# A change to a kernel

A Trainium2 kernel in raw Bass. Each change is traced through the code before it is run; then its result is given, and at the end why.

## The inputs

From the reference program:

~~~python
D_MODEL = 1024
BATCH = 1
SEQ = 2048
DEPTH = 1
DEC_BATCH = 8
DEC_SEQ = 16
PAST_LEN = 512
CHUNK = 64
D_MIX = 2 * D_MODEL
D_SSM = D_MIX // 2
SSD_HEAD_DIM = 64
N_SSD_HEADS = D_SSM // SSD_HEAD_DIM
N_SSD_GROUPS = 2
D_STATE = 128
CONV_W = 4
CONV_DIM = D_SSM + 2 * N_SSD_GROUPS * D_STATE
D_ATT = D_MIX - D_SSM
ATT_HEAD_DIM = 128
N_ATT_HEADS = D_ATT // ATT_HEAD_DIM
N_KV_HEADS = 2
IDX_HEADS = 8
IDX_DIM = 64
TOPK_MAX = 256
Q_BLOCK = 128
ALPHA = (2.0 * DEPTH) ** 0.25
BETA = (8.0 * DEPTH) ** -0.25
LN_EPS = 1e-5
RMS_EPS = 1e-5
SPLITS = (D_SSM,
          CONV_DIM,
          N_SSD_HEADS,
          N_ATT_HEADS * ATT_HEAD_DIM,
          N_KV_HEADS * ATT_HEAD_DIM,
          N_KV_HEADS * ATT_HEAD_DIM,
          D_ATT,
          IDX_HEADS * IDX_DIM,
          IDX_DIM,
          IDX_HEADS)
D_IN = sum(SPLITS)
kernel_name = 'hybrid_ssd_dsa_streaming_step'
F32 = jnp.float32
_drawn_inputs = setup_inputs
def setup_inputs(seed: int = 0) -> dict:
    key = jax.random.key(seed)
    ks = jax.random.split(key, 18)
    nrm = jax.random.normal
    dt0 = jnp.exp(jax.random.uniform(ks[9], (N_SSD_HEADS,), minval=math.log(1e-3), maxval=math.log(1e-1)))
    return {
        'x_prompt': nrm(ks[0], (BATCH, SEQ, D_MODEL), F32),
        'x_sample': nrm(ks[1], (DEC_BATCH, DEC_SEQ, D_MODEL), F32),
        'cache_k': nrm(ks[2], (DEC_BATCH, PAST_LEN, N_KV_HEADS, ATT_HEAD_DIM), F32),
        'cache_v': nrm(ks[3], (DEC_BATCH, PAST_LEN, N_KV_HEADS, ATT_HEAD_DIM), F32),
        'cache_kidx': nrm(ks[4], (DEC_BATCH, PAST_LEN, IDX_DIM), F32),
        'state_ssm': 0.1 * nrm(ks[5], (DEC_BATCH, N_SSD_HEADS, SSD_HEAD_DIM, D_STATE), F32),
        'state_conv': nrm(ks[6], (DEC_BATCH, CONV_W - 1, CONV_DIM), F32),
        'w_in': nrm(ks[7], (D_MODEL, D_IN), F32) * D_MODEL ** -0.5,
        'conv_w': nrm(ks[8], (CONV_W, CONV_DIM), F32) * CONV_W ** -0.5,
        'conv_b': 0.01 * nrm(ks[10], (CONV_DIM,), F32),
        'dt_bias': dt0 + jnp.log(-jnp.expm1(-dt0)),
        'a_log': jnp.log(jax.random.uniform(ks[11], (N_SSD_HEADS,), minval=1.0, maxval=16.0)),
        'd_skip': 1.0 + 0.1 * nrm(ks[12], (N_SSD_HEADS,), F32),
        'ssd_norm_w': 1.0 + 0.1 * nrm(ks[13], (D_SSM,), F32),
        'w_out': nrm(ks[14], (D_MIX, D_MODEL), F32) * (D_MIX ** -0.5) * BETA,
        'ln_g': 1.0 + 0.1 * nrm(ks[15], (D_MODEL,), F32),
        'ln_b': 0.01 * nrm(ks[16], (D_MODEL,), F32),
    }
def setup_inputs(seed=0):
    import zlib
    import numpy as np
    out = dict(_drawn_inputs(seed))
    spreads = {}
    factors = {'conv_b': 3.419, 'd_skip': 2.823, 'ln_b': 5.74}
    for name, (base, spread) in spreads.items():
        noise = np.random.default_rng([zlib.crc32(name.encode()), seed]).standard_normal(out[name].shape)
        drawn = base * np.exp(spread * noise) if base else spread * noise
        out[name] = __import__('jax').numpy.asarray(drawn.astype(out[name].dtype))
    for name, factor in factors.items():
        out[name] = (out[name] * factor).astype(out[name].dtype)
    return out
~~~

## The kernel

This version passes the check below. Parts that the changes do not touch are left out, as marked.

~~~python
from contextlib import ExitStack
import numpy as np
import concourse.bass as bass
from concourse import mybir
from concourse.alu_op_type import AluOpType as ALU
F32 = mybir.dt.float32
BF16 = mybir.dt.bfloat16
I32 = mybir.dt.int32
F32R = mybir.dt.float32r
ACT = mybir.ActivationFunctionType
P = 128
D = 1024
SEQ = 2048
NB, NT = 8, 16
PAST = 512
CHUNK = 64
# ... lines 17 to 19 left out
AH, HD, KVG = 8, 128, 2
IH, ID = 8, 64
TOPK = 256
# ... lines 23 to 25 left out
SLOPES = [2.0 ** (-8.0 * h / AH) for h in range(1, AH + 1)]
EPS = 1e-5
BIG = 1e30
# ... lines 29 to 32 left out
TOK = SEQ + P
# ... lines 34 to 38 left out
SEL0 = TOPK // P
SEL = [ST] + list(range(SEL0, TILES))
def keys_of(t):
    return LS if t == ST else P * (t + 1)
# ... lines 43 to 58 left out
def conv_tile(dve, v, rp, rs, acc, par, last3, conv, n):
    wgt = [par[:, NB * 3 + j:NB * 3 + j + 1] for j in range(4)]
    bias = par[:, NB * 3 + 4:NB * 3 + 5]
# ... lines 62 to 72 left out
    v.tensor_copy(last3[:, 0:3], rp[:, SEQ:]).then_inc(conv, 1)
    v.tensor_copy(last3[:, 3:].rearrange("p (b j) -> p b j", j=3), rs[:, :, NT:]).then_inc(conv, 1)
def wait(eng, sem, value):
    if value > 0:
        eng.wait_ge(sem, value)
SBUF_END = 229344
class Build:
    def __init__(self, nc, ins, outs):
# ... lines 81 to 92 left out
        self.featT = nc.dram_tensor("featT", [22, P, TOK], F32).ap()
# ... lines 94 to 115 left out
    def sem(name):
        s = ctx.enter_context(nc.semaphore(name))
        ctx.callback(nc.gpsimd.sem_clear, s)
        return s
    return sem
def stage_index(nc, b):
    with ExitStack() as ctx:
        sem = semaphores(nc, ctx)
        PS, S = b.PS, b.S
# ... lines 125 to 218 left out
        with nc.Block() as block:
            @block.sync
            def _(sp):
                sp.dma_start(b.ident[:, :], b.ins["c_ident"]).then_inc(c_in, 16)
# ... lines 223 to 227 left out
                for half in range(2):
                    kk = slice(4 * half, 4 * half + 4)
                    for d, c, n in ((0, C_QI, 4 * P), (4 * P, C_KI, ID), (4 * P + ID, C_DT, H),
                                    (4 * P + ID + H, C_WI, IH)):
                        sp.dma_start(raw[:, kk, d:d + n], b.w_cols(c, n)[:, kk, :]).then_inc(raw_in[half], 16)
# ... lines 233 to 278 left out
            def _(pe):
                mm = nc.tensor.matmul
# ... lines 281 to 363 left out
            def _(act):
                cp = nc.scalar.copy
                def turn(t):
# ... lines 367 to 375 left out
                    if t == 3:
                        for half in range(2):
                            act.wait_ge(raw_in[half], 64)
                            cp(wp[0][:, 4 * half:4 * half + 4, :], raw[:, 4 * half:4 * half + 4, :]).then_inc(w_hi, 1)
# ... lines 380 to 415 left out
            def _(dve):
                v = nc.vector
                def turn(t):
# ... lines 419 to 425 left out
                    if t == 3:
                        for half in range(2):
                            kk = slice(4 * half, 4 * half + 4)
                            dve.wait_ge(w_hi, half + 1)
                            v.tensor_tensor(wp[1][:, kk, :], raw[:, kk, :], wp[0][:, kk, :], ALU.subtract
                                            ).then_inc(w_lo, 1)
                def done(c, f):
                    n, w = 5 * c + f, CUTS[c][1]
                    if f < 4:
                        for r in range(2):
                            q, other = slice(r * ID, (r + 1) * ID), slice((1 - r) * ID, (2 - r) * ID)
                            dve.wait_ge(q_hi, 2 * (4 * c + f) + r + 1)
                            v.tensor_tensor(qs[other, c % 2, 2 * f + r, 0:w], PS[q, 2 + n % 2, 0:w],
                                            qs[q, c % 2, 2 * f + r, 0:w], ALU.subtract).then_inc(q_lo, 1)
# ... lines 440 to 446 left out
                def back(j):
# ... lines 448 to 455 left out
                    v.tensor_scalar(b.wi[:, ts, :], b.dw[:, ts, H:], IH ** -0.5, None, ALU.mult).then_inc(wi_done, 1)
# ... lines 457 to 490 left out
def stage_project(nc, b):
    with ExitStack() as ctx:
        sem = semaphores(nc, ctx)
        PS, S = b.PS, b.S
# ... lines 495 to 577 left out
        SUM = [SEL.index(t) for t in range(TILES - 1, 9, -1)]
# ... lines 579 to 581 left out
        PASSES, PASS_US = 33, 19.0
# ... lines 583 to 602 left out
        with nc.Block() as block:
            @block.sync
            def _(sp):
# ... lines 606 to 615 left out
                def load_tokens(f):
                    sp.dma_start(rp[:, f % 2, 3:], b.featT[f, :, 0:SEQ]).then_inc(tok_in[f % 2], 16)
                    sp.dma_start(rs[:, f % 2, :, 3:], b.featT[f, :, SEQ:].rearrange("p (b t) -> p b t", b=NB)
                                 ).then_inc(tok_in[f % 2], 16)
                def store_masks(tiles, signal):
                    for t in tiles:
                        sp.wait_ge(sel, 2 + 5 * (SEL.index(t) + 1))
                        sp.dma_start(b.masks[:, SOFF[t]:SOFF[t] + keys_of(t)], mask_at(t)).then_inc(signal, 16)
# ... lines 624 to 690 left out
            def _(act):
                def high(blk):
                    if blk < NBLK:
                        if blk >= 2:
                            act.wait_ge(proj, used[blk - 2])
                        for kh in range(2):
                            act.wait_ge(raw_in[kh], 16 * (blk + 1))
                            nc.scalar.copy(wp[0][:, blk % 2, 4 * kh:4 * kh + 4, :], raw[:, kh]).then_inc(w_hi, 1)
# ... lines 699 to 708 left out
                ac(sp_e[:], sp_e[:], ACT.Exp, scale=-1.0).then_inc(pre_a, 1)
# ... lines 710 to 715 left out
                for blk in range(NBLK):
                    while r < used[blk]:
# ... lines 718 to 720 left out
                        for q in range(q, q + sums_before[r]):
                            j, rows = SUM[q % len(SUM)], (junk, tie)[q % 2]
                            L, into = keys_of(SEL[j]), above if q // len(SUM) == PASSES - 1 else count
                            act.wait_ge(compared, q + 1)
                            ac(rows[:, 0:L], rows[:, 0:L], ACT.Copy, accum_out=into[:, j:j + 1]).then_inc(summed, 1)
# ... lines 726 to 770 left out
            def _(dve):
# ... lines 772 to 775 left out
                def counts(n, against, op, into):
# ... lines 777 to 783 left out
                    def direct(i):
                        q, j = n * len(DIRECT) + i, DIRECT[i]
                        L = keys_of(SEL[j])
# ... lines 787 to 798 left out
                v.tensor_tensor(dt, dt, dtb[:, :].unsqueeze(1).to_broadcast([P, NTL, H]), ALU.add).then_inc(pre_v, 1)
                dve.wait_ge(pre_a, 2)
                v.tensor_scalar(sp_u[:], sp_e[:], 1.0, None, ALU.add).then_inc(pre_v, 1)
                dve.wait_ge(pre_v, 2)
                v.tensor_scalar(sp_d[:], sp_u[:], -1.0, 1e-12, ALU.add, ALU.max).then_inc(pre_v, 1)
# ... lines 804 to 807 left out
                v.tensor_tensor(sp_l[:], sp_l[:], sp_d[:], ALU.mult).then_inc(pre_v, 1)
                v.tensor_scalar(sp_u[:], sp_u[:], 1.0, None, ALU.is_equal).then_inc(pre_v, 1)
                dve.wait_ge(pre_v, 6)
                v.tensor_tensor(sp_l[:], sp_l[:], sp_u[:], ALU.add).then_inc(pre_v, 1)
                dve.wait_ge(pre_v, 7)
                v.tensor_tensor(sp_l[:], sp_l[:], sp_e[:], ALU.mult).then_inc(pre_v, 1)
                dve.wait_ge(pre_v, 8)
                v.scalar_tensor_tensor(dt, dt, 0.0, sp_l[:], ALU.max, ALU.add).then_inc(pre_v, 1)
                dve.wait_ge(pre_v, 9)
                dve.wait_ge(pre_a, 4)
                v.scalar_tensor_tensor(b.a[:], dt, -1.0, aneg[:, :].unsqueeze(1).to_broadcast([P, NTL, H]),
                                       ALU.mult, ALU.mult).then_inc(pre_v, 1)
# ... lines 820 to 847 left out
                v.tensor_tensor(room[:, :], want[:, :], above[:, :], ALU.subtract).then_inc(sel, 1)
                n = 2
                for j in range(NSEL):
                    L = keys_of(SEL[j])
                    th = candf[:, j:j + 1]
                    dve.wait_ge(sel, n)
                    v.tensor_scalar(tie[:, 0:L], tile_scores(j), th, None, ALU.is_equal).then_inc(sel, 1)
                    dve.wait_ge(sel, n + 1)
                    v.tensor_tensor_scan(rank[:, 0:L], tie[:, 0:L], tie[:, 0:L], 0.0, ALU.add, ALU.max)
                    v.tensor_scalar(junk[:, 0:L], tile_scores(j), th, None, ALU.is_ge).then_inc(sel, 1)
                    dve.wait_ge(sel, n + 2)
                    v.tensor_tensor(rank[:, 0:L], rank[:, 0:L], tie[:, 0:L], ALU.mult).then_inc(sel, 1)
                    dve.wait_ge(sel, n + 3)
                    v.scalar_tensor_tensor(tie[:, 0:L], rank[:, 0:L], room[:, j:j + 1], junk[:, 0:L],
                                           ALU.is_le, ALU.mult).then_inc(sel, 1)
                    dve.wait_ge(sel, n + 4)
                    v.tensor_scalar(mask_at(SEL[j]), tie[:, 0:L], BIG, -BIG, ALU.mult, ALU.add).then_inc(sel, 1)
# ... lines 865 to 877 left out
class Attend:
    def __init__(self, b):
        m = b.map("attend", b.s_at)
        self.kp = [m("kh", [P, KVG, SEQ], F32R), m("kl", [P, KVG, SEQ], F32R)]
        self.vp = [m("vh", [P, TILES, KVG * HD], F32R), m("vl", [P, TILES, KVG * HD], F32R)]
        self.lg = m("lg", [P, 8, SEQ])
        self.pt = [m("pth", [P, 3, 4, P], F32R), m("ptl", [P, 3, 4, P], F32R)]
        self.qraw_at = m.end
        self.qraw = m("qraw", [P, AH // KVG, P])
        self.qp = [m("qh", [P, 2, AH // KVG, P], F32R), m("ql", [P, 2, AH // KVG, P], F32R)]
        self.za_at = m.end
        self.za, self.att = m("za", [P, 2, AH // KVG * HD]), m("att", [P, 2, AH // KVG * HD])
        self.oT = m("oT", [P, 512])
        self.bias_at = m.end
        self.bias = m("bias", [P, 2, SEQ])
        self.ndist = m("ndist", [P, SEQ])
        self.far_raw = b.map("attend_raw", m.end)("far", [P, SEQ])
# ... lines 895 to 901 stand in the diff
    def k_first(self, g):
        return self.bias[:, 1, 1024 + 512 * g:1536 + 512 * g]
    def v_first(self, i):
        return self.bias[:, 0, 1024 + 512 * i:1536 + 512 * i].rearrange("p (t c) -> p t c", c=KVG * HD)
def stage_ssd(nc, b):
    with ExitStack() as ctx:
        sem = semaphores(nc, ctx)
        sb = b.map("ssd", b.work)
        PS = b.PS
# ... lines 911 to 929 left out
        identb, laterb = sb("identb", [P, P], BF16), sb("laterb", [P, 2, P], BF16)
# ... lines 931 to 962 left out
        fin_turned, fin_out, out_st = sem("fin_turned"), sem("fin_out"), sem("out_st")
        pad = sem("pad")
        s_turned, s_out = sem("s_turned"), sem("s_out")
# ... lines 966 to 974 stand in the diff
            return slice(order[p] * P, (order[p] + 1) * P)
        def bc(ap, n):
            return ap.unsqueeze(2).to_broadcast([P, ap.shape[1], n])
        def heads(ap):
            return ap.rearrange("p (h c) -> p h c", c=HP)
        with nc.Block() as block:
            @block.sync
            def _(sp):
# ... lines 983 to 992 left out
                load_state(0)
                for dst, src in ((later, "c_later"), (all_, "c_all"), (seq, "c_seq")):
                    sp.dma_start(dst[:], b.ins[src]).then_inc(c_in, 16)
# ... lines 996 to 1012 stand in the diff
                    load_state(k)
                for p in range(1, 3):
                    load_x(p)
                for i in range(3):
# ... lines 1017 to 1022 left out
                for p in range(NTL):
# ... lines 1024 to 1029 left out
                    if 2 <= p < 10:
                        q = p - 2
                        sp.wait_ge(new_done, 8 * (q + 1))
                        sp.dma_start(b.ssm_s.rearrange("b (q r) p n -> (r p) q b n", r=2)[:, q], sn[:, q]
# ... lines 1034 to 1043 stand in the diff
                             fin.rearrange("p (q n) -> p q n", n=NS)).then_inc(out_st, 16)
                sp.wait_ge(out_st, 16 * 9)
                sp.wait_ge(l_st, 16 * 6)
# ... lines 1047 to 1050 left out
            def _(pe):
                mm = nc.tensor.matmul
                def head(p):
# ... lines 1054 to 1056 left out
                    mm(PS[:, 6, 0:H], upto[:, v, :], a[:, t, :], start=True, stop=True)
                    mm(PS[:, 6, H:2 * H], all_[:, v, :], a[:, t, :], start=True, stop=True)
                    for gr in range(2):
                        mm(PS[:, 6, P + gr * P:2 * P + gr * P], b.BC[:, gr, cols], b.BC[:, 2 + gr, cols],
# ... lines 1061 to 1084 left out
                mm(PS[:, 4, 0:P], a3[:, ST, :], upto[:, 1, :], start=True, stop=True).then_inc(at_ready, 1)
# ... lines 1086 to 1141 left out
                for p in range(NTL):
# ... lines 1143 to 1165 left out
                    if p:
# ... lines 1167 to 1169 left out
                        for gr in range(2):
                            last = mm(PS[:, 4 + gr, :], btok[:, p % 2, gr, :], xw[:, gr * 512:(gr + 1) * 512],
# ... lines 1172 to 1175 left out
                        cumulated(p + 2, 0)
                pe.wait_ge(s_new, TILES + 1)
                for q in range(8):
# ... lines 1179 to 1189 stand in the diff
                ac = nc.scalar.activation
                def factors(p):
                    act.wait_ge(cum_out, p + 1)
# ... lines 1193 to 1200 left out
                    nc.scalar.copy(btok[:, p % 2], PS[:, 7, 0:2 * NS].rearrange("p (g n) -> p g n", g=2)
# ... lines 1202 to 1225 left out
                for i in range(3):
                    act.wait_ge(l_turned, i + 1)
                    nc.scalar.copy(ends[:, i, :], PS[0:27, 5 + i, :]).then_inc(l_out, 1)
                act.wait_ge(bs_turned, 1)
                nc.scalar.copy(btok_s[:], PS[:, 5, 0:2 * NS].rearrange("p (g n) -> p g n", g=2)).then_inc(bs_out, 1)
# ... lines 1231 to 1243 left out
                for p in range(NTL):
                    if p + 1 < NTL:
                        decays(p + 1)
                    if p:
                        squares(p - 1)
                    if p + 2 < NTL:
# ... lines 1250 to 1260 stand in the diff
                v = nc.vector
                v.memset(a3, 0.0).then_inc(a_zero, 1)
                dve.wait_ge(a_zero, 1)
# ... lines 1264 to 1267 left out
                v.tensor_copy(identb[:, :], b.ident[:, :]).then_inc(picked, 1)
                v.tensor_tensor(pick1[:, :], b.ident[:, 0:H], b.ident[:, 64:64 + H], ALU.add).then_inc(picked, 1)
                dve.wait_ge(picked, 2)
                v.tensor_tensor(pick1[:, :], pick1[:, :], b.ident[:, 96:96 + H], ALU.add).then_inc(picked, 1)
                dve.wait_ge(picked, 3)
                v.tensor_copy(pick[:], pick1[:, :].unsqueeze(2).to_broadcast([P, H, P])).then_inc(picked, 1)
                def parts(pairs, n):
                    for sums, r, l in pairs:
                        v.tensor_copy(r, sums).then_inc(split, 1)
                    for i, (sums, r, l) in enumerate(pairs):
                        dve.wait_ge(split, n + i + 1)
                        v.tensor_tensor(l[64:P], sums[64:P], r[64:P], ALU.subtract).then_inc(split, 1)
                def finer(cols, n):
# ... lines 1281 to 1283 left out
                    v.tensor_tensor(rest[96:P, cols], rest[96:P, cols], rows3[96:P, cols], ALU.subtract).then_inc(split, 1)
# ... lines 1285 to 1306 left out
                def segments(t, gr):
# ... lines 1308 to 1310 left out
                    v.tensor_tensor(seg[:, t % 2, gr], PS[:, 0:2, :].rearrange("p a (h c) -> p (a h) c", c=P),
                                    bc(neg[:, t % 3, 8 * gr:8 * gr + 8], P), ALU.add).then_inc(seg_done, 1)
                def weigh(t, gr):
                    dve.wait_ge(dec_ready, 2 * t + gr + 1)
                    v.tensor_tensor(seg[:, t % 2, gr], seg[:, t % 2, gr],
                                    PS[:, 6, P + gr * P:2 * P + gr * P].unsqueeze(1).to_broadcast([P, 8, P]),
                                    ALU.mult).then_inc(m_ready, 1)
# ... lines 1318 to 1324 left out
                for p in range(NTL):
# ... lines 1326 to 1332 left out
                    v.tensor_tensor(heads(g[:, s, :]), heads(PS[:, 4:6, :].rearrange("p a c -> p (a c)")),
                                    bc(ex[:, p % 3, H:2 * H], HP), ALU.mult).then_inc(yo_used, 1)
# ... lines 1335 to 1340 left out
                    v.tensor_tensor(g[:, s, :], g[:, s, :], PS[:, 2:4, :].rearrange("p a c -> p (a c)"), ALU.add
                                    ).then_inc(y_used, 1)
                    if 1 <= p <= 8:
# ... lines 1344 to 1346 left out
                        for k in range(NB):
                            v.scalar_tensor_tensor(sn[:, q, k, :], sn[:, q, k, :], decS[:, q, k:k + 1],
                                                   PS[:, k // 4, (k % 4) * NS:(k % 4 + 1) * NS],
                                                   ALU.mult, ALU.add).then_inc(new_done, 1)
                    if p:
                        dve.wait_ge(st_ready, p)
                        dve.wait_ge(s_scaled, p)
                        v.tensor_tensor(St[:, :], St[:, :], PS[:, 4:6, :].rearrange("p a c -> p (a c)"), ALU.add
# ... lines 1355 to 1388 stand in the diff
                gp.memset(cpad[:], 0.0).then_inc(pad, 1)
                pool.wait_ge(pad, 1)
                for gr in range(2):
                    for k in range(NB):
                        last = gp.tensor_copy(cpad[:, gr, k, k * NT:(k + 1) * NT],
                                              b.BC[:, 2 + gr, SEQ + k * NT:SEQ + (k + 1) * NT])
                    last.then_inc(pad, 1)
                gp.tensor_copy(heads(aexp[:, :]), bc(a[:, ST, :], HP)).then_inc(pad, 1)
                pool.wait_ge(bs_out, 1)
                pool.wait_ge(c_in, 16 * 3)
                for gr in range(2):
                    gp.tensor_tensor(bseq[:, gr], btok_s[:, gr, :].unsqueeze(1).to_broadcast([P, NB, NS]),
                                     seq[:, :].unsqueeze(2).to_broadcast([P, NB, NS]), ALU.mult).then_inc(pad, 1)
                for p in range(NTL):
# ... lines 1403 to 1406 left out
                    gp.tensor_tensor(heads(dst[:, :]), heads(x[:, p % 3, :]), bc(ex[:, p % 3, 0:H], HP), ALU.mult
                                     ).then_inc(signal, 1)
                    if p:
                        pool.wait_ge(yo_ready, p + 1)
                        pool.wait_ge(s_new, p)
                        gp.tensor_tensor(heads(St[:, :]), heads(St[:, :]), bc(ex[:, p % 3, 2 * H:3 * H], HP), ALU.mult
                                         ).then_inc(s_scaled, 1)
                    pool.wait_ge(sk_ready, p + 1)
                    pool.wait_ge(y_used, p + 1)
                    gp.tensor_tensor(g[:, p % 2, :], g[:, p % 2, :], skip[:, p % 2, :], ALU.add).then_inc(y_skip, 1)
# ... lines 1417 to 1428 stand in the diff
        PS = b.PS
        at1 = b.attend
        kp, vp, lg, pt, qraw, qp = at1.kp, at1.vp, at1.lg, at1.pt, at1.qraw, at1.qp
        za, att, oT, bias, ndist, mask, mask01 = at1.za, at1.att, at1.oT, at1.bias, at1.ndist, at1.mask, at1.mask01
        mx, nm, rs, ri = at1.mx, at1.nm, at1.rs, at1.ri
        NSLOT = 8
        PT_BANK = (4, 5, 7)
        GH = AH // KVG
        biased, v1_hi, v1_lo, root = sem("biased"), sem("v1_hi"), sem("v1_lo"), sem("root")
        mask_in = [sem("mask_in0"), sem("mask_in1")]
# ... lines 1439 to 1441 left out
        lg_ready, lg_used, nm_ready, p_ready = sem("lg_ready"), sem("lg_used"), sem("nm_ready"), sem("p_ready")
# ... lines 1443 to 1449 left out
        half0, block0 = [0], [0]
# ... lines 1451 to 1573 left out
        with nc.Block() as block:
            @block.sync
            def _(sp):
                def load_kv(j):
                    for g in range(KVG):
                        sp.dma_start(lg[:, g, 512 * j:512 * (j + 1)], b.featT[20 + g, :, 512 * j:512 * (j + 1)]
                                     ).then_inc(kv_in[j], 16)
                    for i in range(2):
                        sp.dma_start(v_raw(j, i),
                                     b.v_p[(4 * j + 2 * i) * P:(4 * j + 2 * i + 2) * P, :].rearrange(
# ... lines 1584 to 1590 stand in the diff
                    t, g = n // KVG, n % KVG
                    wait(sp, q_lo, n - 2)
                    sp.dma_start(qraw[:], b.featT[12 + GH * g:12 + GH * (g + 1), :, t * P:(t + 1) * P].rearrange(
# ... lines 1594 to 1609 left out
                def load_keys(s):
                    wait(sp, s_k_turned, KVG * (s - 1))
                    sp.dma_start(kin[:, s % 2], b.ins["cache_k"][s].rearrange("(k p) g d -> p k (g d)", p=P)
                                 ).then_inc(s_k_in[s % 2], 16)
                def load_values(s):
                    wait(sp, s_v_lo, s - 1)
                    sp.dma_start(vraw[:, s % 2, 0:NKB - 1, :],
                                 b.ins["cache_v"][s].rearrange("(k p) g d -> p k (g d)", p=P)
                                 ).then_inc(s_v_in[s % 2], 16)
                    sp.dma_start(vraw[0:NT, s % 2, NKB - 1, :], b.v_s[s * NT:(s + 1) * NT, :]
                                 ).then_inc(s_v_in[s % 2], 16)
# ... lines 1621 to 1634 left out
                def load_first():
                    sp.wait_ge(lg_used, half0[-1])
                    sp.wait_ge(pt_ready, block0[NU - 1])
                    load_keys(0)
                    sp.dma_start(sq[:], b.featT[12:20, :, SEQ:TOK].rearrange("h p c -> p h c")).then_inc(s_q_in, 16)
# ... lines 1640 to 1720 left out
                sp.wait_ge(s_att_st, 16 * AH)
# ... lines 1722 to 1733 left out
            def _(pool):
                def parts(n):
                    pool.wait_ge(q_in, 16 * (n - 1))
                    pool.wait_ge(lg_ready, half0[GH * (n - 1)])
                    nc.gpsimd.tensor_copy(qp[0][:, n % 2], qraw[:]).then_inc(q_hi, 1)
                    pool.wait_ge(q_hi, n - 1)
                    nc.gpsimd.tensor_tensor(qp[1][:, n % 2], qraw[:], qp[0][:, n % 2], ALU.subtract
# ... lines 1741 to 1751 stand in the diff
                    nc.gpsimd.memset(vraw[:, :, NKB - 1, :], 0.0).then_inc(s_zero, 1)
                    for x in range(2):
                        nc.gpsimd.memset(sqp[x][:].bitcast(F32), 0.0).then_inc(s_zero, 1)
# ... lines 1755 to 1757 left out
                def sample_q():
                    def part(x, g):
                        return sqp[x][:, :, g, g * P // KVG:(g + 1) * P // KVG].rearrange("p s (h t) -> p s h t", t=NT)
                    def group(g):
                        return sq[:, g * AH // KVG:(g + 1) * AH // KVG, :].rearrange("p h (s t) -> p s h t", t=NT)
# ... lines 1763 to 1766 left out
                    for g in range(KVG):
                        pool.wait_ge(s_q_hi, g + 1)
                        nc.gpsimd.tensor_tensor(part(1, g), group(g), part(0, g), ALU.subtract).then_inc(s_q_lo, 1)
                def sample_table():
                    nc.gpsimd.tensor_copy(sident[:, :], b.ident[:, :]).then_inc(s_table, 1)
                    for h in range(AH):
                        nc.gpsimd.tensor_copy(srows[:, :, h, :], b.ident[:, :].rearrange("p (s t) -> p s t", t=NT)
# ... lines 1774 to 1778 left out
                def new_keys(s):
                    own = slice(s * NT, (s + 1) * NT)
                    wait(pool, s_lg_ready, s - 1)
                    nc.gpsimd.tensor_copy(skp[0][:, :, s % 2, PAST:LS], skn[:, :, own]).then_inc(s_new_hi, 1)
# ... lines 1783 to 1794 stand in the diff
                    if n % 2 and (n + 3) // 2 < TILES:
                        make_bias((n + 3) // 2)
                    if n == NU - 2:
# ... lines 1798 to 1806 left out
                    nc.gpsimd.tensor_tensor(att[:, n % 2, :], att[:, n % 2, :], za[:, n % 2, :], ALU.mult
# ... lines 1808 to 1811 left out
                pool.wait_ge(s_za_in, 16 * AH)
                nc.gpsimd.tensor_tensor(satt[:], satt[:], sza[:], ALU.mult).then_inc(s_gated, 1)
            @block.tensor
            def _(pe):
                mm = nc.tensor.matmul
                def piece(hc, i):
                    n, j = hc // GH, hc % GH
                    t, g = n // KVG, n % KVG
                    if hc % (4 * AH) == 0 and i == 0:
                        wait(pe, kv_lo, 4 * (hc // (4 * AH)))
# ... lines 1822 to 1825 left out
                    wait(pe, lg_used, k - 1)
# ... lines 1827 to 1842 left out
                def product(n, kb):
                    g, c = n % KVG, block0[n] + kb
                    pe.wait_ge(pt_lo, c + 1)
                    if n == 0:
                        pe.wait_ge(v1_lo, 2)
# ... lines 1848 to 1927 left out
                pe.wait_ge(lg_used, half0[-1])
# ... lines 1929 to 1934 left out
                pe.wait_ge(s_table, 4 + AH)
# ... lines 1936 to 1985 left out
            def _(act):
                cp = nc.scalar.copy
                def keys_values(j):
                    if j == 0:
                        for i in range(2):
                            cp(vp[0][:, 2 * i:2 * i + 2, :], at1.v_first(i)).then_inc(v1_hi, 1)
                        return
                    act.wait_ge(kv_in[j], 64)
                    for g in range(KVG):
                        cp(kp[0][:, g, 512 * j:512 * (j + 1)], lg[:, g, 512 * j:512 * (j + 1)]).then_inc(kv_hi, 1)
                    for i in range(2):
                        t = 4 * j + 2 * i
                        cp(vp[0][:, t:t + 2, :], v_raw(j, i)).then_inc(kv_hi, 1)
# ... lines 1999 to 2001 left out
                def exps(hc):
                    t = hc // AH
                    L, s, m = keys_of(t), hc % NSLOT, hc % (3 * GH)
                    act.wait_ge(nm_ready, hc + 1)
                    wait(act, normed, hc // GH - 2)
                    nc.scalar.activation(lg[:, s, 0:L], lg[:, s, 0:L], ACT.Exp, bias=nm[:, m:m + 1],
                                         scale=slope(hc), accum_out=rs[:, m:m + 1]).then_inc(p_ready, 1)
# ... lines 2009 to 2013 left out
                def out(n):
# ... lines 2015 to 2017 left out
                    if n == 20:
# ... lines 2019 to 2021 left out
                        nc.scalar.activation(b.rstd[:], b.rstd[:], ACT.Exp, scale=-0.5).then_inc(root, 1)
# ... lines 2023 to 2059 left out
                for s in range(NB):
# ... lines 2061 to 2066 left out
                    nc.scalar.activation(slg[:, s % 2, 0:LS].rearrange("p (i c) -> p i c", c=CW), both, ACT.Exp,
                                         bias=snm[:, s:s + 1], accum_out=srs[:, s:s + 1]).then_inc(s_p_ready, 1)
# ... lines 2069 to 2082 left out
                for t in range(NTL):
# ... lines 2084 to 2086 left out
                    nc.scalar.activation(rstd[:, :], mv[:, 1:2], ACT.Ln, bias=b.eps[:, :]).then_inc(rstd_ready, 1)
                    act.wait_ge(rstd_ready, 2 * t + 1)
                    nc.scalar.activation(rstd[:, :], rstd[:, :], ACT.Exp, scale=-0.5).then_inc(rstd_ready, 1)
            @block.vector
            def _(dve):
                v = nc.vector
                def keys_values(j):
                    for g in range(KVG):
                        cols = slice(512 * j, 512 * (j + 1))
                        dve.wait_ge(kv_hi, 4 * (j - 1) + g + 1)
                        v.tensor_tensor(kp[1][:, g, cols], lg[:, g, cols], kp[0][:, g, cols], ALU.subtract
                                        ).then_inc(kv_lo, 1)
                    for i in range(2):
                        t = 4 * j + 2 * i
                        dve.wait_ge(kv_hi, 4 * (j - 1) + 3 + i)
                        v.tensor_tensor(vp[1][:, t:t + 2, :], v_raw(j, i), vp[0][:, t:t + 2, :], ALU.subtract
                                        ).then_inc(kv_lo, 1)
                    dve.wait_ge(kv_lo, 4 * j)
                def piece(hc, i):
                    t, s = hc // AH, hc % (3 * GH)
                    if hc % (4 * AH) == 0 and i == 0 and t:
                        keys_values(t // 4)
                    c0, w = halves[t][i]
                    k = half0[hc] + i
                    dve.wait_ge(lg_ready, k + 1)
                    if i:
                        dve.wait_ge(lg_used, k)
# ... lines 2114 to 2120 stand in the diff
                                           op1=ALU.max, accum_out=mx[:, s:s + 1]).then_inc(lg_used, 1)
                    if i == len(halves[t]) - 1:
                        dve.wait_ge(lg_used, half0[hc + 1])
# ... lines 2124 to 2129 stand in the diff
                def back(n):
                    r, s = GH * (n % 3), n % 2
                    v.reciprocal(ri[:, r:r + GH], rs[:, r:r + GH]).then_inc(ri_done, 1)
# ... lines 2133 to 2135 left out
                    for j in range(GH):
                        last = v.tensor_scalar(att[:, s, j * HD:(j + 1) * HD], PS[:, 6, j * P:(j + 1) * P],
                                               ri[:, r + j:r + j + 1], None, ALU.mult)
# ... lines 2139 to 2142 left out
                def keys_low(s):
                    for g in range(KVG):
                        dve.wait_ge(s_k_hi, KVG * s + g + 1)
                        v.tensor_tensor(skp[1][:, g, s % 2, 0:PAST], PS[:, g, :], skp[0][:, g, s % 2, 0:PAST],
                                        ALU.subtract).then_inc(s_k_lo, 1)
# ... lines 2148 to 2160 left out
                def w_low(k):
# ... lines 2162 to 2164 left out
                    v.tensor_tensor(w_part(1, k), w_raw(k), w_part(0, k), ALU.subtract).then_inc(w_lo, 1)
                def scale(t):
# ... lines 2167 to 2169 left out
                    for gr in range(2):
                        cols = slice(gr * 512, (gr + 1) * 512)
                        v.tensor_scalar(mix[t % 3][:, cols], mix[t % 3][:, cols], b.rstd[:, t, gr:gr + 1], None,
                                        ALU.mult).then_inc(scaled, 1)
# ... lines 2174 to 2191 left out
                for s in range(NB):
# ... lines 2193 to 2196 left out
                    v.tensor_scalar(snm[:, s:s + 1], smx[:, s:s + 1], -1.0, None, ALU.mult).then_inc(s_nm_ready, 1)
# ... lines 2198 to 2203 left out
                    v.tensor_tensor(spt[1][:, :], PS[:, 4:6, :].rearrange("p a c -> p (a c)")[:, 0:LP], spt[0][:, :],
                                    ALU.subtract).then_inc(s_pt_lo, 1)
# ... lines 2206 to 2220 left out
                for t in range(NTL):
# ... lines 2222 to 2227 left out
                    for d in range(2):
                        dve.wait_ge(proj, 2 * t + d + 1)
                        cols = slice(d * 512, (d + 1) * 512)
                        v.scalar_tensor_tensor(hid[:, s, cols], hid[:, s, cols], ALPHA, PS[:, 4 + 2 * (t % 2) + d, :],
                                               ALU.mult, ALU.add).then_inc(hsum, 1)
# ... lines 2233 to 2242 left out
                    v.tensor_tensor(hid[:, s, :], hid[:, s, :], lng[:, :], ALU.mult).then_inc(ln, 1)
                    dve.wait_ge(ln, 5 * t + 5)
                    v.tensor_tensor(hid[:, s, :], hid[:, s, :], lnb[:, :], ALU.add).then_inc(y_ready, 1)
# ... lines 2246 to 2248 left out
        b.PS = ctx.enter_context(nc.psum_tensor("PS", [P, 8, 512], F32))
        keep = b.map("all", 0)
        b.ident = keep("ident", [P, P])
# ... lines 2252 to 2310 left out
~~~

## The check

Each version is built for the chip and then run in the instruction-level simulator with its race detector on. The run must end, and the outputs must be finite and agree with the reference within bounds. A version can fail by a data race, a semaphore race, a deadlock, NaN or inf, wrong values, a read of memory that it has not written, or a refusal by the build. The simulator fills memory that was never written with NaN and refuses most reads of bytes that still belong to an earlier tile. The race detector takes semaphore waits and drains, with what follows from them, as order. Queue order serves between TensorE's matmuls and transposes, except in the row-tile case below; on another engine it does not order a compute instruction's write after an earlier compute instruction's read, whatever the distance. It also counts as data races, when nothing orders them, two engines on one PSUM bank and 32-partition quadrant, reads included; two matmuls from different row tiles of one tiling mode into one bank and quadrant; and two Pool instructions in which different Q7 cores both read or both write the same 16 partitions, the cores being counted from each operand's start partition. A wait on an engine's compute instruction covers its earlier compute instructions. Most reads of SBUF or PSUM bytes last written under another tensor's name are refused, padding included.

## Change 1, to the kernel above

~~~diff
--- before.py
+++ after.py
@@ -895,7 +895,6 @@
         self.mask = m("mask", [P, 2, SEQ], BF16)
         self.mask01 = m("mask01", [P, 3 * P], BF16)
         self.pos, self.half, self.near = m("pos", [P, SEQ], BF16), m("half", [P, P], BF16), m("near", [P, P], BF16)
-        self.identb = m("identb", [P, P], BF16)
         self.mx, self.nm, self.rs, self.ri = (m(n, [P, 3 * AH // KVG]) for n in ("mx", "nm", "rs", "ri"))
         self.end = m.end
         self.near_raw = m("near_raw", [P, 2 * P])
@@ -966,9 +965,9 @@
         dS_ready, dS_exp = sem("dS_ready"), sem("dS_exp")
         at1 = b.attend
         far_in, k1_in, v1_in = sem("far_in"), sem("k1_in"), sem("v1_in")
-        far_zero, far_cast, d_ready, d_out, low_mask = (sem("far_zero"), sem("far_cast"), sem("d_ready"), sem("d_out"),
-                                                        sem("low_mask"))
+        far_cast, d_ready, d_out, low_mask = sem("far_cast"), sem("d_ready"), sem("d_out"), sem("low_mask")
         k1_hi, k1_lo, q1_in, q1_hi, q1_lo = sem("k1_hi"), sem("k1_lo"), sem("q1_in"), sem("q1_hi"), sem("q1_lo")
+        q_raw = [at1.qraw[:], at1.far_raw[:, 0:AH // KVG * P].rearrange("p (h c) -> p h c", c=P)]
         new_ready, new_done = sem("new_ready"), sem("new_done")
         order = [ST] + list(range(TILES))
         def own(p):
@@ -996,17 +995,19 @@
                 load_state(1)
                 load_x(0)
                 sp.dma_start(dsk[:, :], b.ins["d_skip"].partition_broadcast(P)).then_inc(k_in, 16)
-                def load_attend():
+                def load_far():
                     sp.dma_start(at1.far_raw[0:3, :], b.ins["c_pos"]).then_inc(far_in, 16)
                     sp.dma_start(at1.near_raw[0:3, 0:P], b.ins["c_slope"][:, 0, 0, :]).then_inc(far_in, 16)
                     sp.dma_start(at1.near_raw[:, P:2 * P], b.ins["c_near"][:, 0, :]).then_inc(far_in, 16)
+                def load_keys():
                     for g in range(KVG):
                         sp.dma_start(at1.k_first(g), b.featT[20 + g, :, 0:512]).then_inc(k1_in, 16)
+                def load_values():
                     for i in range(2):
                         sp.dma_start(at1.v_first(i), b.v_p[2 * i * P:(2 * i + 2) * P, :].rearrange(
                             "(t p) c -> p t c", p=P)).then_inc(v1_in, 16)
                 def load_q(n):
-                    sp.dma_start(at1.qraw[:], b.featT[12 + 4 * n:16 + 4 * n, :, 0:P].rearrange("h p c -> p h c")
+                    sp.dma_start(q_raw[n], b.featT[12 + 4 * n:16 + 4 * n, :, 0:P].rearrange("h p c -> p h c")
                                  ).then_inc(q1_in, 16)
                 for k in range(2, NB):
                     wait(sp, sn_in[k % 2], 16 * (k // 2))
@@ -1034,10 +1035,15 @@
                                      ).then_inc(out_st, 16)
                     if p == 9:
                         sp.wait_ge(l_st, 16 * 6)
-                        load_attend()
+                        load_far()
+                    if p == 10:
+                        load_keys()
+                    if p == 11:
+                        load_values()
+                    if p == 12:
                         load_q(0)
-                    if p == 12:
-                        sp.wait_ge(q1_lo, 1)
+                    if p == 13:
+                        sp.wait_ge(far_cast, 1)
                         load_q(1)
                 sp.wait_ge(fin_out, 1)
                 sp.dma_start(b.ssm_p.rearrange("b (q r) p n -> (r p) (b q) n", r=2),
@@ -1179,11 +1185,12 @@
                     last = nc.tensor.transpose(PS[:, q // 4, (q % 4) * P:(q % 4 + 1) * P],
                                                St[:, q * P:(q + 1) * P], b.ident[:, :])
                 last.then_inc(fin_turned, 1)
-                pe.wait_ge(far_cast, 4)
+                pe.wait_ge(far_cast, 3)
                 pe.wait_ge(y_used, NTL)
                 for e in range(4):
-                    last = mm(PS[:, 2 + e, :], at1.half[:, :], at1.pos[:, e * 512:(e + 1) * 512], start=True, stop=(e < 3))
-                last = mm(PS[:, 5, 512 - P:], at1.identb[:, :], at1.near[:, :], start=False, stop=True)
+                    last = mm(PS[:, 2 + e, :], at1.half[0:3, :], at1.pos[0:3, e * 512:(e + 1) * 512], start=True,
+                              stop=(e < 3))
+                last = mm(PS[:, 5, 512 - P:], identb[:, :], at1.near[:, :], start=False, stop=True)
                 last.then_inc(d_ready, 1)
             @block.scalar
             def _(act):
@@ -1250,11 +1257,22 @@
                         factors(p + 2)
                     if p + 1 < NTL:
                         skipped(p + 1)
-                    if p == 12:
+                    if p == 10:
+                        act.wait_ge(far_in, 48)
+                        nc.scalar.copy(at1.pos[0:3, :], at1.far_raw[0:3, :]).then_inc(far_cast, 1)
+                    if p == 11:
+                        nc.scalar.copy(at1.half[0:3, :], at1.near_raw[0:3, 0:P]).then_inc(far_cast, 1)
+                        nc.scalar.copy(at1.near[:, :], at1.near_raw[:, P:2 * P]).then_inc(far_cast, 1)
+                    if p in (12, 13):
                         act.wait_ge(out_st, 16 * 8)
                         act.wait_ge(k1_in, 32)
-                        for gr in range(KVG):
-                            nc.scalar.copy(at1.kp[0][:, gr, 0:512], at1.k_first(gr)).then_inc(k1_hi, 1)
+                        nc.scalar.copy(at1.kp[0][:, p - 12, 0:512], at1.k_first(p - 12)).then_inc(k1_hi, 1)
+                    if p in (14, 15):
+                        act.wait_ge(q1_in, 16 * (p - 13))
+                        nc.scalar.copy(at1.qp[0][:, p - 14], q_raw[p - 14]).then_inc(q1_hi, 1)
+                act.wait_ge(d_ready, 1)
+                nc.scalar.activation(at1.ndist[:, 0:1536], PS[:, 2:5, :].rearrange("p a c -> p (a c)"), ACT.Copy,
+                                     scale=1.0 / SLOPES[0]).then_inc(d_out, 1)
                 squares(NTL - 1)
             @block.vector
             def _(dve):
@@ -1355,34 +1373,28 @@
                                         ).then_inc(s_new, 1)
                     if p + 2 < NTL:
                         cums(p + 2)
-                    if p == 11:
-                        v.memset(at1.pos[:], 0.0)
-                        v.memset(at1.half[:], 0.0).then_inc(far_zero, 1)
-                        v.memset(at1.mask01[:], 0.0).then_inc(low_mask, 1)
-                        dve.wait_ge(low_mask, 1)
-                        for t in range(SEL0):
-                            e = t * P + keys_of(t)
-                            last = v.memset(at1.mask01[0:CHUNK, e - CHUNK:e], -BIG)
-                        last.then_inc(low_mask, 1)
-                    if p == 12:
-                        dve.wait_ge(far_in, 48)
-                        dve.wait_ge(far_zero, 1)
-                        v.tensor_copy(at1.pos[0:3, :], at1.far_raw[0:3, :]).then_inc(far_cast, 1)
-                        v.tensor_copy(at1.half[0:3, :], at1.near_raw[0:3, 0:P]).then_inc(far_cast, 1)
-                        v.tensor_copy(at1.near[:, :], at1.near_raw[:, P:2 * P]).then_inc(far_cast, 1)
-                        v.tensor_copy(at1.identb[:, :], b.ident[:, :]).then_inc(far_cast, 1)
-                    if p == 13:
-                        for gr in range(KVG):
-                            dve.wait_ge(k1_hi, gr + 1)
-                            v.tensor_tensor(at1.kp[1][:, gr, 0:512], at1.k_first(gr), at1.kp[0][:, gr, 0:512], ALU.subtract
-                                            ).then_inc(k1_lo, 1)
                 dve.wait_ge(fin_turned, 1)
                 for j in range(2):
                     last = v.tensor_copy(fin[:, j * 512:(j + 1) * 512], PS[:, j, :])
                 last.then_inc(fin_out, 1)
+                v.memset(at1.mask01[:], 0.0).then_inc(low_mask, 1)
+                for gr in range(KVG):
+                    dve.wait_ge(k1_hi, gr + 1)
+                    v.tensor_tensor(at1.kp[1][:, gr, 0:512], at1.k_first(gr), at1.kp[0][:, gr, 0:512], ALU.subtract
+                                    ).then_inc(k1_lo, 1)
+                dve.wait_ge(low_mask, 1)
+                for t in range(SEL0):
+                    e = t * P + keys_of(t)
+                    last = v.memset(at1.mask01[0:CHUNK, e - CHUNK:e], -BIG)
+                last.then_inc(low_mask, 1)
                 dve.wait_ge(d_ready, 1)
-                v.tensor_scalar(at1.ndist[:, :], PS[:, 2:6, :].rearrange("p a c -> p (a c)"), 1.0 / SLOPES[0], None,
-                                ALU.mult).then_inc(d_out, 1)
+                v.tensor_scalar(at1.ndist[:, 1536:], PS[:, 5, :], 1.0 / SLOPES[0], None, ALU.mult).then_inc(d_out, 1)
+                dve.wait_ge(low_mask, 2)
+                dve.wait_ge(d_out, 1)
+                for t in range(SEL0):
+                    L = keys_of(t)
+                    v.tensor_tensor(at1.bias[:, t, 0:L], at1.ndist[:, SEQ - L:], at1.mask01[:, t * P:t * P + L], ALU.add
+                                    ).then_inc(d_out, 1)
             @block.gpsimd
             def _(pool):
                 gp = nc.gpsimd
@@ -1417,12 +1429,9 @@
                     pool.wait_ge(y_skip, p + 1)
                     pool.wait_ge(zs_in[p % 2], 16 * (p // 2 + 1))
                     gp.tensor_tensor(g[:, p % 2, :], g[:, p % 2, :], zs[:, p % 2, :], ALU.mult).then_inc(g_ready, 1)
-                    if p in (10, 13):
-                        n = (10, 13).index(p)
-                        pool.wait_ge(q1_in, 16 * (n + 1))
-                        gp.tensor_copy(at1.qp[0][:, n], at1.qraw[:]).then_inc(q1_hi, 1)
-                        pool.wait_ge(q1_hi, n + 1)
-                        gp.tensor_tensor(at1.qp[1][:, n], at1.qraw[:], at1.qp[0][:, n], ALU.subtract).then_inc(q1_lo, 1)
+                for n in range(2):
+                    pool.wait_ge(q1_hi, n + 1)
+                    gp.tensor_tensor(at1.qp[1][:, n], q_raw[n], at1.qp[0][:, n], ALU.subtract).then_inc(q1_lo, 1)
 def stage_tail(nc, b):
     with ExitStack() as ctx:
         sem = semaphores(nc, ctx)
@@ -1584,7 +1593,7 @@
                                          "(t p) c -> p t c", p=P)).then_inc(kv_in[j], 16)
                 def load_mask(t):
                     if t >= 4:
-                        sp.wait_ge(biased, t - 1)
+                        sp.wait_ge(biased, t - 1 - SEL0)
                     sp.dma_start(mask[:, t % 2, 0:keys_of(t)], b.masks[:, SOFF[t]:SOFF[t] + keys_of(t)]
                                  ).then_inc(mask_in[t % 2], 16)
                 def load_q(n):
@@ -1741,11 +1750,10 @@
                                             ).then_inc(q_lo, 1)
                 def make_bias(t):
                     L = keys_of(t)
-                    if t >= SEL0:
-                        pool.wait_ge(mask_in[t % 2], 16 * (t // 2))
-                        pool.wait_ge(lg_used, half0[AH * (t - 1)])
-                    m01 = mask01[:, t * P:t * P + L] if t < SEL0 else mask[:, t % 2, 0:L]
-                    nc.gpsimd.tensor_tensor(bias[:, t % 2, 0:L], ndist[:, SEQ - L:], m01, ALU.add).then_inc(biased, 1)
+                    pool.wait_ge(mask_in[t % 2], 16 * (t // 2))
+                    pool.wait_ge(lg_used, half0[AH * (t - 1)])
+                    nc.gpsimd.tensor_tensor(bias[:, t % 2, 0:L], ndist[:, SEQ - L:], mask[:, t % 2, 0:L], ALU.add
+                                            ).then_inc(biased, 1)
                 def prepare():
                     pool.wait_ge(lg_used, half0[-1])
                     pool.wait_ge(pt_ready, block0[NU - 1])
@@ -1783,12 +1791,6 @@
                     pool.wait_ge(s_new_hi, s + 1)
                     nc.gpsimd.tensor_tensor(skp[1][:, :, s % 2, PAST:LS], skn[:, :, own],
                                             skp[0][:, :, s % 2, PAST:LS], ALU.subtract).then_inc(s_new_lo, 1)
-                make_bias(0)
-                for i in range(2):
-                    pool.wait_ge(v1_hi, i + 1)
-                    nc.gpsimd.tensor_tensor(vp[1][:, 2 * i:2 * i + 2, :], at1.v_first(i), vp[0][:, 2 * i:2 * i + 2, :],
-                                            ALU.subtract).then_inc(v1_lo, 1)
-                make_bias(1)
                 for n in range(NU):
                     if n + 2 < NU:
                         parts(n + 2)
@@ -2114,7 +2116,7 @@
                     elif hc >= 3 * GH:
                         dve.wait_ge(p_ready, hc - 3 * GH + 1)
                         dve.wait_ge(nm_ready, hc - 3 * GH + 1)
-                    dve.wait_ge(biased, t + 1)
+                    wait(dve, biased, t + 1 - SEL0)
                     src = PS[:, 2 * (k % 2):2 * (k % 2) + 2, :].rearrange("p a c -> p (a c)")[:, 0:w]
                     v.tensor_tensor_reduce(out=lg[:, hc % NSLOT, c0:c0 + w], in0=src, in1=bias[:, t % 2, c0:c0 + w],
                                            scale=1.0, scalar=mx[:, s:s + 1] if i else -3e38, op0=ALU.add,
@@ -2124,6 +2126,11 @@
                         v.tensor_scalar(nm[:, s:s + 1], mx[:, s:s + 1], -slope(hc), None, ALU.mult).then_inc(nm_ready, 1)
                 def block(n, kb):
                     c = block0[n] + kb
+                    if n == 0:
+                        for i in range(2):
+                            dve.wait_ge(v1_hi, i + 1)
+                            v.tensor_tensor(vp[1][:, 2 * i:2 * i + 2, :], at1.v_first(i), vp[0][:, 2 * i:2 * i + 2, :],
+                                            ALU.subtract).then_inc(v1_lo, 1)
                     dve.wait_ge(pt_hi, c + 1)
                     v.tensor_tensor(pt[1][:, c % 3].rearrange("p h c -> p (h c)"), PS[:, PT_BANK[c % 3], :],
                                     pt[0][:, c % 3].rearrange("p h c -> p (h c)"), ALU.subtract).then_inc(pt_lo, 1)
~~~

### Trace

1. Hunks in order.
 - `Attend`: drops the map entry `identb`; later names and `near_raw` move down by 256 bytes per partition.
 - SSD setup: drops `far_zero`; adds `q_raw` = `qraw` and a view of `far_raw[:, 0:512]`.
 - SP: splits `load_attend` into `load_far` (p=9), `load_keys` (p=10), `load_values` (p=11), `load_q(0)` (p=12) and `load_q(1)` (p=13, after `far_cast` 1).
 - PE: waits `far_cast` 3, contracts 3 rows, uses the SSD `identb`.
 - Act: takes the casts (p=10, 11), the key copies (p=12, 13), the q copies (p=14, 15) and the first 1536 columns of `ndist`.
 - DVE: `mask01`, key low parts, last 512 columns of `ndist`, and two `bias` adds.
 - Pool: only q low parts.
 - Tail: `biased` counts shift by `SEL0`; `make_bias(0/1)` go; the value low parts move to DVE `block(0, …)`.

2. Space and names. The map shrinks, so no sum is needed. `near_raw` is used by name. SSD `identb` is `[P, P]` BF16, written by `v.tensor_copy(identb[:, :], b.ident[:, :]).then_inc(picked, 1)`. Does PE's last matmul follow it? DVE runs `dve.wait_ge(picked, 2)` afterwards, and PE waits `y_used` NTL, incremented by later DVE work. That closes it.

3. Partial rows. `pos[0:3]` and `half[0:3]` are written whole by Act (2048 and 128 columns), and PE reads only those rows, so no zero fill is needed. Banks 2 to 5 each get one start matmul; bank 5 columns 384:512 then take the `near` product with `start=False`. The Trainium skill's PSUM page says such a matmul adds where the bit is set, and the e=3 matmul set it. Both contractions start at partition 0. The values match the old sum with its zero rows.

4. `far_cast`: one Act increment at p=10 and two at p=11, so 3 covers all three copies. `load_q(1)` overwrites `far_raw[:, 0:512]` after `far_cast` 1, the copy that reads rows 0:3 of it. Act needs `far_in` 48, from three DMAs at SP p=9, so the total is unambiguous. `k1_in` 32 covers two DMAs, also a total.

5. Deadlock question. Act at p=12 needs SP's p=10 loads and the eight stores, the last of which is issued at SP p=9. Act at p=14 needs SP p=12, and Act at p=15 needs SP p=13, which needs Act p=10. Each points backwards. After its loop Act waits `d_ready`, before `squares(NTL-1)`; PE needs `far_cast` 3 and `y_used` 17. DVE's p=16 addition uses slot 0 of `g`, whose earlier squares are those of p=14. Printed lines show no cycle; some SP and DVE waits are left out.

6. `q1_in`. SP issues `load_q(0)` at p=12 and `load_q(1)` at p=13; both end in `.then_inc(q1_in, 16)`. Act at p=14 runs `act.wait_ge(q1_in, 16 * (p - 13))`, hence 16, then reads `q_raw[0]`. Formerly the second load waited `q1_lo` 1, which followed the wait for 16. That wait has gone. Does `far_cast` 1 replace it? No, Act raises it at p=10, before even q load 0. Could another printed line make SP at p=13 wait for Act's p=14 wait? The printed SP loop has none; lines 1024 to 1029 are left out, and an SP step 13 depending on Act step 14 is not shown.

7. So both loads can be in flight with the value at 0 before Act's wait. The Trainium skill's DMA page warns that two in-flight DMAs sharing one semaphore can fill each other's count, and that one queue does not order their completion. Eight completions from each can satisfy 16 while `qraw` is incomplete. The wait can be met by different increments, and the read of `qraw` loses its order with load 0. The wait for 32 at p=15 is a total and sound, but it comes after the copy at p=14.

8. `d_out`. Act increments it once after `ndist[:, 0:1536]`; DVE increments it once after `ndist[:, 1536:]`. Then DVE runs `dve.wait_ge(d_out, 1)`. Both producers start on the same `d_ready` 1. Which increment meets 1? Either. If Act's comes first, DVE goes on without completion of its own tensor_scalar. For t=0, L=128, it reads `ndist[:, 1920:]`; for t=1, L=256, it reads `ndist[:, 1792:]`. Both ranges are DVE's write.
 Does program order help? The skill's Vector page says the DRAIN does not make a same-engine read-after-write safe. Does `low_mask` 2 help? It was raised by a memset before the tensor_scalar, so it covers nothing after it. This is a second wait with two possible increments, and it is wholly visible.

9. PSUM at that point: Act reads banks 2 to 4 and DVE reads bank 5 after `d_ready`. No bank is shared. The operands are fp32 reads into SBUF, legal for both engines.

10. `mask01`: the full memset raises `low_mask` to 1, the partial ones to 2, both DVE. Writes land at e=128 (columns 64:128) and e=384 (320:384), rows 0:64. `bias` writes 0:128 and 0:256 are clear of `k_first` and `v_first`, which begin at column 1024. Key low parts follow `k1_hi` 1 and 2.

11. Tail counts. `make_bias(2)` is the first increment of `biased`; hc for t=2 waits for 3-2=1. `load_mask(4)` waits 4-1-2=1, which is the bias of t=2, the former user of slot 0. The last, t=15, waits 14. These agree. The v low parts come before `pt_lo` at n=0; each `block(0, kb)` call would repeat them, but t=0 has one key block of 128, so there is one call and `v1_lo` is 2.

12. Weighing. The arithmetic, the counts of `biased` and the bank split hold. Two waits are ambiguous: `q1_in` 16 at Act p=14, and `d_out` 1 on DVE. Each also leaves a data access unordered, but the cause is the semaphore, and in both cases the ambiguous wait comes before the unordered read. `q1_in` is reached first. The forecast is a semaphore race, with a data-race report as the nearer alternative.

Verdict before the run: it fails with a semaphore race (chance of passing: 4 in 100).

### Result

The version failed with a semaphore race.

~~~text
SemaphoreRace: Activation (I-18129) waits for semaphore $228 q1_in >= 16, which can be met by SP (I-16329) (incremented it to 16) and also by SP (I-16337) (incremented it to 32): on hardware the wait may pass after either.
~~~

## Trying a fix

Steps 6 and 7 found it: Activation I-18129 waits for `q1_in` 16, while both SP loads, I-16329 and I-16337, may be in flight. SP must wait for 16 before `load_q(1)`. Step 8's `d_out` 1 has the same slip; 2 counts both `ndist` writers.

~~~diff
--- before.py
+++ after.py
@@ -1045,4 +1045,5 @@
                     if p == 13:
                         sp.wait_ge(far_cast, 1)
+                        sp.wait_ge(q1_in, 16)
                         load_q(1)
                 sp.wait_ge(fin_out, 1)
@@ -1391,5 +1392,5 @@
                 v.tensor_scalar(at1.ndist[:, 1536:], PS[:, 5, :], 1.0 / SLOPES[0], None, ALU.mult).then_inc(d_out, 1)
                 dve.wait_ge(low_mask, 2)
-                dve.wait_ge(d_out, 1)
+                dve.wait_ge(d_out, 2)
                 for t in range(SEL0):
                     L = keys_of(t)
~~~

Load 1 now follows all sixteen increments of load 0, so Act's wait for 16 counts load 0 alone. The new SP wait needs only a DMA issued at p=12. `d_out` 2 is the total of Act and DVE before the bias adds, which follow the wait. Act needs nothing from DVE after `d_ready`, so no cycle appears. The main remaining risk is an aliasing or order fault in left-out lines, hidden by the first message. Chance of passing: 80 in 100.

The patched version passed the check.

The pass shows that the check finds no fault once both waits are mended; its one message named only `q1_in`, the patch was not run on a chip, and no run tested either hunk alone. It cures both faults but adds more order than needed. SP is held until load 0 lands, so the two q loads no longer overlap, and DVE waits for Act's 1536 columns, which its bias adds never read.

## Why change 1 failed

The Trainium skill's DMA page gives the rule: two DMAs in flight on one semaphore can fill each other's count. Before the change `sp.wait_ge(q1_lo, 1)` protected the second load, since Pool raised `q1_lo` only after its own wait for 16. On a chip that page reports stale partitions in this pattern; here Act could copy an incomplete `qraw` into `qp[0]`. That outcome was not run.

The trace in hindsight. The forecast was right. Steps 6 and 7 decided it. Step 6 left lines 1024 to 1029 open; the message settles that nothing there orders SP's second load after Act's wait. Step 8's second ambiguous wait, `dve.wait_ge(d_out, 1)`, was real by the code but is not in the message; the patched version raises it to 2, the total of the two `ndist` writers. Step 5 found no cycle but rested partly on left-out lines; the patched version, even with its added SP wait, ran to its end in the simulator.

To carry over. When a change swaps the wait ahead of a second DMA on a shared semaphore, check that the new wait still follows the consumer's wait for the first 16, or the first DMA's completion. When a copy is split over two engines, check that a wait for 1 on their shared semaphore cannot be met by the other engine.
